# A change to a kernel

A Trainium2 kernel in raw Bass. Each change is traced through the code before it is run; then its result is given, and at the end why.

## The inputs

From the reference program:

~~~python
D_MODEL = 1024
BATCH = 1
SEQ = 256
DEPTH = 1
HEAD_DIM = 64
N_HEADS_A = D_MODEL // (2 * HEAD_DIM)
N_HEADS_B = D_MODEL // (2 * HEAD_DIM)
WIDTH_A = N_HEADS_A * HEAD_DIM
WIDTH_B = N_HEADS_B * HEAD_DIM
MIX_WIDTH = WIDTH_A + WIDTH_B
N_IDX_HEADS = 8
IDX_DIM = 64
TOPK_MAX = 256
D_FF = 2816
N_BUCKETS = 32
MAX_DISTANCE = 128
SPARSE_BLOCK = 32
SB_BLOCK = 128
N_SUBLAYERS = 3
N_MOD = 3 * N_SUBLAYERS
EPS = 1e-6
IN_SIZES = [WIDTH_A, WIDTH_A, WIDTH_A, N_IDX_HEADS * IDX_DIM, IDX_DIM, N_IDX_HEADS,
            WIDTH_B, WIDTH_B, WIDTH_B]
IN_COLS = sum(IN_SIZES)
IN_SPLITS = list(np.cumsum(IN_SIZES)[:-1])
FOURIER_GROUPS = 4
FOURIER_WIDTH = D_MODEL // 2
FOURIER_GROUP_DIM = FOURIER_WIDTH // FOURIER_GROUPS
MLA_HEADS = 8
QK_NOPE_DIM = 64
QK_ROPE_DIM = 32
V_HEAD_DIM = (D_MODEL // 2) // MLA_HEADS
Q_LORA_RANK = 384
KV_LORA_RANK = 256
Q_BLOCK = 128
ROPE_THETA = 10000.0
NORM_EPS = 1e-6
N_ADA = 9
SPLIT_1 = FOURIER_WIDTH
SPLIT_2 = SPLIT_1 + Q_LORA_RANK
def setup_inputs(seed=0):
    out = dict(first_inputs(seed))
    for name, value in second_inputs(seed + 1).items():
        if name != "x":
            out[name + "_2"] = value
    return out
def setup_inputs(seed=0):
    import zlib
    import numpy as np
    out = dict(_drawn_inputs(seed))
    spreads = {}
    factors = {'g_out_a': 5.218,
     'g_out_b': 5.179,
     'ada_b_2': 4.914,
     'ffn1_norm_2': 8.0,
     'mix_norm_2': 8.0,
     'q_norm_2': 8.0,
     'w_q_up_2': 8.0,
     'kv_norm_2': 8.0,
     'w_kv_up_2': 3.713,
     'w_mla_out_2': 3.765,
     'ffn2_norm_2': 55.033,
     'final_norm_2': 8.753}
    for name, (base, spread) in spreads.items():
        noise = np.random.default_rng([zlib.crc32(name.encode()), seed]).standard_normal(out[name].shape)
        drawn = base * np.exp(spread * noise) if base else spread * noise
        out[name] = __import__('jax').numpy.asarray(drawn.astype(out[name].dtype))
    for name, factor in factors.items():
        out[name] = (out[name] * factor).astype(out[name].dtype)
    return out
~~~

## The kernel

This version passes the check below. Parts that the changes do not touch are left out, as marked.

~~~python
import itertools
from contextlib import ExitStack
import concourse.bass as bass
from concourse import mybir
F32 = mybir.dt.float32
F32R = mybir.dt.float32r
I32 = mybir.dt.int32
ALU = mybir.AluOpType
ACT = mybir.ActivationFunctionType
AX = mybir.AxisListType
P = 128
D = 1024
S = 256
T = S // P
KD = D // P
# ... lines 16 to 18 left out
NB = 512
PIECE = 2048
LO_CUT = 1408
OUT_CUT = 704
H = 8
HALF = H // 2
DH = 64
Q = 32
CAUSAL = 384
# ... lines 28 to 42 left out
def program(nc, a, out):
    ctx = ExitStack()
    with ctx:
        def sb(name, shape, dt=F32):
            return ctx.enter_context(nc.sbuf_tensor(name, shape, dt))
        def sem(name):
            return ctx.enter_context(nc.semaphore(name))
# ... lines 50 to 55 left out
        nT_hi, nT_lo = nT_both[:, :, 0, :], nT_both[:, :, 1, :]
# ... lines 57 to 74 left out
        ident = sb("ident", [P, P])
        ones = sb("ones", [P, P])
# ... lines 77 to 79 left out
        mod_col = sb("mod_col", [P, 6, 2, KD])
        c_in = sb("c_in", [P, 2, KD])
        c_act = sb("c_act", [P, 2, KD])
# ... lines 83 to 90 left out
        ps = ctx.enter_context(nc.psum_tensor("ps", [P, 8, NB], F32))
# ... lines 92 to 113 left out
        first_at = [slots[0:8], slots[8:10] + slots[0:6]]
# ... lines 115 to 153 left out
        raw_loaded = [sem(f"raw_loaded{s}") for s in range(4)]
        hi_ready = [sem(f"hi_ready{s}") for s in range(4)]
        lo_ready = [sem(f"lo_ready{s}") for s in range(4)]
        w_used = [sem(f"w_used{s}") for s in range(4)]
        small_loaded = sem("small_loaded")
        rel_loaded = sem("rel_loaded")
        x_loaded = sem("x_loaded")
# ... lines 161 to 163 left out
        c_ready = sem("c_ready")
        vec_tr = sem("vec_tr")
        vec_ready = sem("vec_ready")
        toe_mm = sem("toe_mm")
        toe_sb = sem("toe_sb")
# ... lines 169 to 175 stand in the diff
        ada_done = [sem(f"ada_done{s}") for s in range(2)]
        pick_ready = sem("pick_ready")
        folded = sem("folded")
        fold_mm = sem("fold_mm")
        gate_vecs = sem("gate_vecs")
# ... lines 181 to 187 stand in the diff
        y_ready = sem("y_ready")
        gated_first = sem("gated_first")
        n_tr = sem("n_tr")
# ... lines 191 to 193 left out
        n_hi = sem("n_hi")
        n_lo = sem("n_lo")
# ... lines 196 to 201 left out
        gate_mm, g_rest, g_sum, u_rest, u_sum = map(sem, ["gate_mm", "g_rest", "g_sum", "u_rest", "u_sum"])
        row_mm, row_silu, row_tr = map(sem, ["row_mm", "row_silu", "row_tr"])
# ... lines 204 to 208 left out
        ki_ready, ki_tr, kiT_ready = map(sem, ["ki_ready", "ki_tr", "kiT_ready"])
        kwT_out, kw_tr = map(sem, ["kwT_out", "kw_tr"])
        idx_mm, idx_relu, idx_acc = map(sem, ["idx_mm", "idx_relu", "idx_acc"])
        score_causal, sel_ready, mask_ready = map(sem, ["score_causal", "sel_ready", "mask_ready"])
        z_mm, z_out, z_abs, z_ln, u_ready, u_masked = map(sem, ["z_mm", "z_out", "z_abs", "z_ln", "u_ready", "u_masked"])
        r_mm, r_out, loga_ready, a_exp, a_masked, ob_mm, ob_out = map(
            sem, ["r_mm", "r_out", "loga_ready", "a_exp", "a_masked", "ob_mm", "ob_out"])
        l_mm, l_out, lmax_ready, p_exp, p_tr, pT_out, oa_mm, oa_out = map(
            sem, ["l_mm", "l_out", "lmax_ready", "p_exp", "p_tr", "pT_out", "oa_mm", "oa_out"])
        osq_done = sem("osq_done")
        pT_dve = sem("pT_dve")
# ... lines 220 to 226 stand in the diff
        qkT_odd = sem("qkT_odd")
        ya_out, yb_out = map(sem, ["ya_out", "yb_out"])
        s_mm, smax_ready, s_exp, s_scaled, s_tr, sT_out, om_mm = map(
            sem, ["s_mm", "smax_ready", "s_exp", "s_scaled", "s_tr", "sT_out", "om_mm"])
        om_split_hi, om_split_lo = map(sem, ["om_split_hi", "om_split_lo"])
        top_found, top_taken, o_ready, ob_ready = map(sem, ["top_found", "top_taken", "o_ready", "ob_ready"])
# ... lines 233 to 242 left out
        ffn_w = {
            "F0": (a["w_ffn_gate"][0, 0], a["w_ffn_up"][0, 0], a["w_ffn_down"][0, 0]),
            "F1": (a["w_ffn_gate"][0, 1], a["w_ffn_up"][0, 1], a["w_ffn_down"][0, 1]),
            "F2": (a["ffn1_w_gate_2"][0], a["ffn1_w_up_2"][0], a["ffn1_w_down_2"][0]),
            "F3": (a["ffn2_w_gate_2"][0], a["ffn2_w_up_2"][0], a["ffn2_w_down_2"][0]),
        }
        NORM = {"F0": 0, "M1": 1, "F1": 2, "F2": 3, "M2": 4, "F3": 5, "end": 6}
        w1, w2 = a["w_ada"][0], a["ada_w_2"][0]
        ada_steps = {
            "F0": [(w1, 2 * D, 3 * D, 0), (w1, 5 * D, 3 * D, 0)],
            "F1": [(w1, 8 * D, D, 0), (w2, 0, 3 * D, 1)],
# ... lines 254 to 260 stand in the diff
            "F1": [(ADA, 1, 0, 3), (ADA + D, 1, 1, 3)],
            "F2": [(0, 1, 3, 4), (D, 1, 4, 4)],
            "F2 late": [(ADA, 1, 6, 5), (ADA + D, 1, 7, 5)],
        }
        fold_gates = {"F0": [0], "F0 late": [1], "F1": [0, 1], "F2 late": [0], "F3": [0]}
        b1, b2 = a["b_ada"][0], a["ada_b_2"][0]
        gates = {
            "F0": [(0, b1[2 * D:3 * D], 0, a["g_post"][0, 0], 0.5), (ADA, b1[5 * D:6 * D], 1, a["g_post"][0, 1], 1.0)],
            "F1": [(0, b1[8 * D:9 * D], 0, a["g_post"][0, 2], 0.5), (ADA + 2 * D, b2[2 * D:3 * D], 0, None, 0.5)],
            "F2": [(2 * D, b2[5 * D:6 * D], 1, None, 1.0)],
            "F3": [(0, b2[8 * D:9 * D], 0, None, 0.5)],
        }
        n_gates = {"F0": 0, "F1": 2, "F2": 4, "F3": 5}
# ... lines 274 to 290 stand in the diff
        w_out = a["w_out"][0].rearrange("(k p) n -> p k n", p=P)
        w_out2 = a["w_out_2"][0].rearrange("(k p) n -> p k n", p=P)
        GROUPS1 = [("vb", 3144), ("qi", 1536), ("qb", 2120), ("kb", 2632), ("ka", 512), ("qa", 0), ("va", 1024)]
# ... lines 294 to 302 left out
        for stage, after in AFTER.items():
# ... lines 304 to 309 left out
        PAIRS = KD // 2
        ON_ACT = [(0, 0, 0), (0, 1, 0), (0, 1, 1), (1, 0, 0), (1, 0, 1), (1, 1, 0), (1, 1, 1)]
        ALL_PAIRS = [(t, p) for t in range(T) for p in range(PAIRS)]
        HALF_PAIRS = [(t, 2 * half + p) for half in range(2) for t in range(T) for p in range(2)]
        NORMS = ["F0", "M1", "O1", "F1", "F2", "M2", "O2", "F3"]
        TRB = {"F0": 0, "M1": 8, "O1": 16, "F1": 20, "F2": 28, "M2": 36, "O2": 44, "F3": 48}
        def pairs_of(f):
# ... lines 317 to 323 stand in the diff
                return [(j, i) for j in range(4) for i in range(2)]
            return [(t, pair, i) for t, pair in pairs_of(f) for i in range(2) if (t, pair, i) not in on_act(f)]
        def pair_count(f, t, pair):
            return TRB[f] + pairs_of(f).index((t, pair)) + 1
        def acts_to(f):
            return sum(len(on_act(g)) for g in NORMS[:NORMS.index(f)])
        def n_base(f):
            return sum(len(on_dve(g)) for g in NORMS[:NORMS.index(f)])
# ... lines 332 to 338 left out
        def h_parts(f):
            return (NC + 1) * FFN.index(f)
        def squares(f, t):
            return 1 + t if f == "F0" else T + 4 * (NORM[f] - 1) + 2 * t + 2
        def raw(s, n=PIECE):
            return e_raw[:, 0:n] if s == SLOT_E else w_raw[:, s, 0:n]
        def hi(s, n=PIECE):
            return e_hi[:, 0:n] if s == SLOT_E else w_hi[:, s, 0:n]
        def lo(s, n=PIECE):
# ... lines 348 to 361 stand in the diff
                e.wait_ge(s, v)
        def gate_up(f, half, c):
            first = isinstance(c, int) and c == 0
            if half:
                if first:
                    return FIRST_B[f], B0[f] if FIRST_B[f] == SLOT_B else D0[f]
                return SLOT_B, c + (B0[f] if FIRST_B[f] == SLOT_B else B0[f] - 1)
            if first:
                return SLOT_E, E0[f]
            return SLOT_A, c + (A0[f] - 1)
# ... lines 372 to 402 left out
        def used(e, piece):
            e.wait_ge(w_used[piece[0]], piece[1] + 1)
# ... lines 405 to 414 left out
        def rms_ready(e, name):
            e.wait_ge(rms_done, RMS.index(name) + 1)
# ... lines 417 to 419 left out
        def probs_ready(e, h):
            if h in PT_DVE:
                e.wait_ge(pT_dve, PT_DVE.index(h) + 1)
            else:
                e.wait_ge(pT_out, [g for g in range(H) if g not in PT_DVE].index(h) + 1)
# ... lines 425 to 431 left out
        def _(sp):
            def raw_free(s, use):
                wait(sp, lo_ready[s], use)
                settle(use)
            def settle(v):
                if not isinstance(v, int):
                    sp.sem_inc(sp_settled, 1)
            def load(s, use, parts):
                raw_free(s, use)
                for dst, src in parts:
                    sp.dma_start(dst, src).then_inc(raw_loaded[s], 16)
# ... lines 443 to 447 left out
            def load_gu(f, half, c):
                wg, wu, _ = ffn_w[f]
                s, use = gate_up(f, half, c)
                dst = raw(s).rearrange("p (k g n) -> p k g n", g=2, n=FC)
                raw_free(s, use)
                for g, w in enumerate((wg, wu)):
                    src = w.rearrange("(k p) n -> p k n", p=P)[:, 4 * half:4 * half + 4, bass.ds(c * FC, FC)]
                    sp.dma_start(dst[:, :, g, :], src).then_inc(raw_loaded[s], 16)
            def load_down(f, c):
# ... lines 457 to 460 left out
                for j in range(2):
                    sp.dma_start(dst[:, j], src[:, bass.ds(c * 2 + j, 1), :].rearrange("p a n -> p (a n)")
                                 if not isinstance(c, int) else src[:, c * 2 + j, :]).then_inc(raw_loaded[s], 16)
            def load_ada(f, half, j):
                if half >= len(ada_steps[f]):
                    return
                w, c0, n, _ = ada_steps[f][half]
                src = w.rearrange("(p j) n -> p j n", j=KD)
                wait(sp, ada_done[half], j + n_ada[f])
                settle(j)
                sp.dma_start(ada_raw[:, half, 0:n], src[:, bass.ds(j, 1), c0:c0 + n].rearrange("p a n -> p (a n)")
# ... lines 472 to 478 stand in the diff
                    load_gu(f, 1, 1)
                wait(sp, h_done, 2 * NORM[f])
                def chunk(c):
# ... lines 482 to 484 left out
                    load_gu(f, 0, c + 1)
# ... lines 486 to 500 left out
                if f == "F0":
                    sp.wait_ge(vec_tr, 1)
                else:
                    sp.wait_ge(gate_small, n_gates[f])
                if f == "F0":
                    sp.dma_start(gki[:], a["g_kidx"].broadcast_to([P, DH])).then_inc(small_loaded, 16)
                    sp.dma_start(freq[:], a["inv_freq"].broadcast_to([P, 16])).then_inc(small_loaded, 16)
                    sp.dma_start(pos_i[:], a["positions_2"].rearrange("a (t p) -> p (a t)", p=P), allow_slow_non_contiguous=True)\
                        .then_inc(small_loaded, 16)
                for i, (_, b, _, post, _) in enumerate(gates[f]):
                    sp.dma_start(gate_in[:, 0, i, :], b.rearrange("(r q) -> r q", q=Q)).then_inc(gate_vecs, 16)
                    if post is not None:
                        sp.dma_start(gate_in[:, 1, i, :], post.rearrange("(r q) -> r q", q=Q)).then_inc(gate_vecs, 16)
# ... lines 514 to 520 left out
            def load_first(half, j):
                dst = first_at[half][j].rearrange("p (m n) -> p m n", n=NB)
                cols = src[:, j, 0:2 * D].rearrange("p (m n) -> p m n", n=D)[:, :, half * NB:(half + 1) * NB]
                sp.dma_start(dst, cols).then_inc(first_loaded[j], 16)
            for j in range(4):
                load_first(0, j)
            for t in range(T):
                sp.dma_start(x_res[:, t, :], a["x"][0, t * P:(t + 1) * P, :]).then_inc(x_loaded, 16)
# ... lines 529 to 543 stand in the diff
            def group1(g, half):
                load_k4(*piece1(half, g), w_in, 4 * half, GROUPS1[g][1], NB)
            wkv = a["w_kv_up_2"][0].rearrange("(k p) n -> p k n", p=P)
            def load2(name):
                s, use = piece2(name)
                if name == "kv_up":
                    dst = raw(s).rearrange("p (k n) -> p k n", n=D)
# ... lines 551 to 568 left out
            for i in range(1, len(GROUPS1)):
                for half in (1, 0):
                    group1(i, half)
                if i == KI + 1:
                    sp.wait_ge(n_lo, TRB["M1"] + 2 * PAIRS)
                    pitch, rows = H * CAUSAL, P // H
                    for p0 in range(0, P, rows):
                        skew = bass.AP(toe_dram.tensor, toe_dram.offset + P - 1 - p0, [[pitch - 1, rows], [CAUSAL, H], [1, S]])
                        sp.dma_start(bias[p0:p0 + rows, :, :], skew).then_inc(bias_loaded, 16)
            for h, n in ((1, 0), (1, 1), (0, 0), (0, 1)):
                load_k4(*out1[h, n], w_out, 4 * h, n * NB, NB)
            sp.wait_ge(oa_mm, 1)
# ... lines 581 to 586 left out
            sp.wait_ge(h_done, 2 * NORM["M2"])
            sp.dma_start(dft[:], a["dft_s"].rearrange("(k p) n -> p k n", p=P)).then_inc(dft_loaded, 16)
            sp.dma_start(dftd[:], a["dft_d"].rearrange("p (k n) -> p k n", n=P)).then_inc(dft_loaded, 16)
            for name in ORDER2[4:]:
                load2(name)
                if name == "out 0 1":
                    sp.wait_ge(om_mm, H // 2)
                    load_gu("F3", 0, 0)
            load_gu("F3", 1, 0)
            nothing = lambda: None
# ... lines 597 to 603 stand in the diff
            sp.wait_ge(out_stored, 16 * T)
        @block.gpsimd
        def _(pool):
            pool.memset(ones[:], 1.0).then_inc(pool_step, 1)
            pool.memset(minus_half[:], -0.5).then_inc(pool_step, 1)
            pool.wait_ge(pool_step, 2)
            pool.affine_select(out=ident[:], in_=ones[:], compare_op=ALU.is_equal, fill=0.0, base=0,
# ... lines 611 to 613 left out
            def rms(name, dst, ss, s, v, more=None):
                pool.wait_ge(s, v)
                if more is None:
                    pool.tensor_scalar(ss, ss, EPS, None, ALU.add).then_inc(pool_step, 1)
                else:
                    pool.tensor_scalar(ss, ss, more, EPS, ALU.add, ALU.add).then_inc(pool_step, 1)
# ... lines 620 to 683 left out
        def _(act):
            copy = lambda o, i: act.activation(o, i, ACT.Copy)
            def split_hi(s, use, n=PIECE):
                act.wait_ge(raw_loaded[s], use * 32 + 32)
                wait(act, w_used[s], use)
                copy(hi(s, n), raw(s, n)).then_inc(hi_ready[s], 1)
# ... lines 690 to 699 left out
            def norm_hi(f, t, pairs):
                for j in pairs:
                    cols = slice(t * P, (t + 1) * P)
                    mine = [i for i in range(2) if (t, j, i) in on_act(f)]
                    if mine:
                        act.wait_ge(n_tr, pair_count(f, t, j))
                        for i in mine:
                            k = 2 * j + i
                            act.activation(nT[:, k, cols], norm_at(f, t, j, i), ACT.Identity,
                                           scale=mod_col[:, NORM[f], 0, k:k + 1], bias=mod_col[:, NORM[f], 1, k:k + 1]).then_inc(n_act, 1)
                    cols_ready(act, f, t, j)
                    copy(nT_hi[:, 2 * j:2 * j + 2, cols], nT[:, 2 * j:2 * j + 2, cols]).then_inc(n_hi, 1)
# ... lines 712 to 743 left out
            def body(f, c, extra=None):
# ... lines 745 to 755 left out
                if wide(f, c):
                    act.wait_ge(gate_mm, wide_at(f, c))
                    act.wait_ge(h_ready, c + i)
                    copy(sil[:], ps[:, 0:2, S:2 * S]).then_inc(g_rest, 1)
# ... lines 760 to 763 left out
                    copy(h_act[:], ps[:, 2:4, S:2 * S]).then_inc(u_rest, 1)
# ... lines 765 to 771 left out
            def row_silu_out(f):
                i = FFN.index(f)
                act.wait_ge(row_mm, STAGES.index(f) + 1)
# ... lines 775 to 777 left out
            def ffn(f, next_e=None, next_b=None, n=PIECE):
# ... lines 779 to 787 left out
                act.wait_ge(h_ready, NC * (FFN.index(f) + 1))
                for j in range(2):
                    copy(nT_hi[:, j, :], h_act[:, j, :]).then_inc(ht_hi, 1)
                if next_b:
                    split_hi(*next_b, n)
            def load_c(i):
                act.dma_start(c_in[:, i, :], a[("c", "c_2")[i]].rearrange("a (p j) -> (a p) j", j=KD)).then_inc(c_loaded, 16)
            def silu_c(i):
                act.wait_ge(c_loaded, 16 * i + 16)
                act.activation(c_act[:, i], c_in[:, i], ACT.Silu).then_inc(c_ready, 1)
# ... lines 798 to 804 left out
            )):
                at = 0
                for name, n in rows:
                    v = a[name]
                    v = v.rearrange("a b n -> (a b n)") if len(v.shape) == 3 else v.rearrange("a n -> (a n)")
                    act.dma_start(vec_rows[at:at + n, blk, :], v.rearrange("(r q) -> r q", q=P)).then_inc(small_loaded, 16)
                    at += n
            load_c(1)
            act.wait_ge(toe_mm, 1)
            copy(toe_rows, ps[:, 0, 0:CAUSAL]).then_inc(toe_sb, 1)
            for t in range(T):
                norm_square("F0", t)
            silu_c(1)
# ... lines 818 to 833 stand in the diff
                used(act, piece1(0, g))
                for b in range(2):
                    copy(qkT[:, i, 2 * b:2 * b + 2, :],
                         ps[:, 2 * (g % 2) + b, :].rearrange("p (k n) -> p k n", n=S)).then_inc(grp_out, 1)
            def row_group(g, i):
                used(act, piece1(0 if g else 1, g))
                for t in range(T):
                    copy(v_row[:, i, t, :], ps[:, 2 * (g % 2) + t, :]).then_inc(grp_out, 1)
# ... lines 842 to 1017 left out
        def _(dve):
            steps = [0]
            def link(ins):
                steps[0] += 1
                ins.then_inc(dve_step, 1)
                dve.wait_ge(dve_step, steps[0])
            def split_lo(s, use, n=PIECE):
                dve.wait_ge(hi_ready[s], use + 1)
                dve.tensor_tensor(lo(s, n), raw(s, n), hi(s, n).bitcast(F32), ALU.subtract).then_inc(lo_ready[s], 1)
# ... lines 1027 to 1036 left out
            def norm_cols(f, t, pair):
                cols = mod_col[:, NORM[f]]
                dve.wait_ge(n_tr, pair_count(f, t, pair))
                for i in range(2):
                    if (t, pair, i) in on_act(f):
                        continue
                    k = 2 * pair + i
                    dve.tensor_scalar(nT[:, k, t * P:(t + 1) * P], norm_at(f, t, pair, i),
                                      cols[:, 0, k:k + 1], cols[:, 1, k:k + 1], ALU.mult, ALU.add).then_inc(n_ready, 1)
            def norm_lo(f, t, pair):
                k, c = slice(2 * pair, 2 * pair + 2), slice(t * P, (t + 1) * P)
                dve.wait_ge(n_hi, pair_count(f, t, pair))
                dve.tensor_tensor(nT_lo[:, k, c], nT[:, k, c], nT_hi[:, k, c].bitcast(F32), ALU.subtract).then_inc(n_lo, 1)
# ... lines 1050 to 1061 left out
            def mods_out(f):
                dve.wait_ge(fold_mm, FOLDS.index(f) + 1)
                for i, (_, blk, m, r) in enumerate(fold_cols.get(f, [])):
                    kind = 1 if m % 3 == 0 else 0
                    for a in range(P // Q):
                        rows = slice(a * Q, (a + 1) * Q)
# ... lines 1068 to 1074 left out
            def gate_out(group, i):
                f = group.split()[0]
                _, _, _, post, factor = gates[f][i]
# ... lines 1078 to 1089 left out
            def ada(f, half, j):
                if half >= len(ada_steps[f]):
                    return
                _, _, n, blk = ada_steps[f][half]
# ... lines 1094 to 1147 left out
            def ffn(f, next_e=None):
# ... lines 1149 to 1162 left out
                for j in range(2):
                    dve.wait_ge(ht_hi, NC + h_parts(f) + j)
                    dve.tensor_tensor(nT_lo[:, j, :], h_act[:, j, :], nT_hi[:, j, :].bitcast(F32), ALU.subtract).then_inc(ht_lo, 1)
# ... lines 1166 to 1174 left out
            def updated(stage, t, n):
                v = slice(n * NB, (n + 1) * NB)
                if stage in POST:
                    ins = dve.scalar_tensor_tensor(x_res[:, t, v], y_row[:, t, v], stat[:, 10 + t:11 + t], x_res[:, t, v],
                                                   ALU.mult, ALU.add)
                else:
                    ins = dve.tensor_tensor(x_res[:, t, v], x_res[:, t, v], y_row[:, t, v], ALU.add)
# ... lines 1182 to 1193 left out
            def second_residual(stage, between):
                dve.wait_ge(gated_first, STAGES.index(stage) + 1)
# ... lines 1196 to 1206 left out
            def boundary(stage, next_b=None):
# ... lines 1208 to 1210 left out
                residual(stage)
                if next_b:
                    lo_rest(next_b[0], LO_CUT)
# ... lines 1214 to 1220 stand in the diff
                    link(gated(stage, 1, 0))
                    updated(stage, 1, 0)
                    dve.wait_ge(h_half, 2 * NORM[f])
                    dve.tensor_tensor(gained_x(1, 0, NB), x_res[:, 1, n0], last_gain[:, n0], ALU.mult).then_inc(gained, 1)
                    link(gated(stage, 1, 1))
# ... lines 1226 to 1248 left out
            def vectors():
                dve.wait_ge(vec_tr, 1)
                for b in range(2):
                    dve.tensor_copy(vec_col[:, b, 0:VECS[b]], ps[:, 7, b * P:b * P + VECS[b]]).then_inc(vec_ready, 1)
# ... lines 1253 to 1259 left out
            dve.wait_ge(c_ready, 1)
            first_sums = first_acc.rearrange("p m n -> p (m n)")
            def first_rows(half, js):
                for j in js:
                    dve.wait_ge(first_loaded[j], 16 * (half + 1))
                    row, c = first_at[half][j], c_act[:, 0, j:j + 1]
# ... lines 1266 to 1275 stand in the diff
                k = slice(4 * half, 4 * half + 4)
                group = f"first {half}"
                dve.wait_ge(fold_mm, FOLDS.index(group) + 1)
                for g in range(P // Q):
                    rows = slice(g * Q, (g + 1) * Q)
                    last = dve.tensor_tensor(mod_col[rows, 0, 1::-1, k],
                                             ps[rows, fold_bank(group), g:Q:P // Q].rearrange("p (m k) -> p m k", k=4),
                                             vec_col[rows, 0, 0:2 * KD].rearrange("p (m k) -> p m k", k=KD)[:, :, k], ALU.add)
# ... lines 1284 to 1321 stand in the diff
            split_lo(*piece1(1, 1))
            used(dve, ki_piece)
            dve.tensor_copy(kwT, ps[0:72, 4, 0:S]).then_inc(kwT_out, 1)
            split_lo(*piece1(0, 1))
            dve.wait_ge(kw_tr, 1)
            for t in range(T):
                link(dve.tensor_copy(kw_row[:, t, :], ps[:, 5, t * 72:t * 72 + 72]))
                link(dve.tensor_scalar(wi[:, t * H:(t + 1) * H], kw_row[:, t, 64:72], (H * DH) ** -0.5, None, ALU.mult))
            link(dve.scalar_tensor_tensor(ki2[:, :, 0:DH], kw_row[:, :, 0:DH], 1.0 / DH, kw_row[:, :, 0:DH], ALU.mult, ALU.mult))
            dve.tensor_reduce(stat[:, 12:14], ki2[:, :, 0:DH], AX.X, ALU.add).then_inc(ki_sq, 1)
# ... lines 1332 to 1345 left out
            for h in range(H):
                dve.wait_ge(idx_relu, h + 1)
                for t in (1, 0):
# ... lines 1349 to 1352 left out
                    else:
                        dve.wait_ge(idx_acc, 2 * h)
                        dve.scalar_tensor_tensor(score[:, cols], relu[:, h % 4, cols], w, score[:, cols],
                                                 ALU.mult, ALU.add).then_inc(idx_acc, 1)
# ... lines 1357 to 1635 left out
        def _(pe):
# ... lines 1637 to 1640 left out
            def weights(s, use):
                pe.wait_ge(lo_ready[s], use + 1)
            def norm_transposes(f, t, pairs=range(PAIRS)):
                for pair in pairs:
                    if f != "F0" and t == 0:
                        if pair < 2:
                            pe.wait_ge(y_ready, 4 * NORM[f] + pair + 1)
                    elif pair % 2 == 0:
                        pe.wait_ge(y_ready, 4 * NORM[f] + 2 * t + pair // 2 + 1)
                    b = norm_bank(f, t, pair)
                    if f != "F0" and t and b in (4, 5):
                        cols_ready(pe, f, 0, b - 4)
                    for i in range(2):
                        k = 2 * pair + i
                        last = pe.transpose(norm_at(f, t, pair, i), y_row[:, t, k * P:(k + 1) * P], ident[:])
                    last.then_inc(n_tr, 1)
# ... lines 1657 to 1659 left out
            def row_group(s, out_banks, n, first_norm=None, k_at=None, nk=4, x=None, start=None, stop=None, tiles=range(T), ks=None):
                for k in ks or range(nk):
                    kk = k_at + k
                    norm_waits(first_norm, tiles, kk)
                    for t in tiles:
                        xh, xl = x or (nT_hi, nT_lo)
                        last = mm3(out_banks[t], xh[:, kk, t * P:(t + 1) * P], xl[:, kk, t * P:(t + 1) * P],
                                   hi(s)[:, k * n:(k + 1) * n], lo(s)[:, k * n:(k + 1) * n],
                                   start=(k == 0 and bool(start)), stop=(k == nk - 1 and bool(stop)))
                return last
# ... lines 1670 to 1686 left out
            def gate_up_half(f, half, c, mid=None, each=None):
                s, use = gate_up(f, half, c)
                weights(s, use)
                if not wide(f, c):
                    col_group(s, half, 2 if isinstance(c, int) and c == 1 else 0, mid=mid, mid_at=2, each=each).then_inc(w_used[s], 1)
                    return
                for blocks in ((range(2), range(2, 4)) if half else (range(4),)):
                    for k, i in itertools.product(range(4), blocks):
                        cols = slice(k * NB + i * P, k * NB + (i + 1) * P)
                        pe.matmul(ps[:, i, :], hi(s)[:, cols], nT_both[:, 4 * half + k].rearrange("p a n -> p (a n)"),
                                  start=(half == 0 and k == 0), stop=False, skip_group_check=True)
                    for k in range(4):
                        kk = 4 * half + k
                        for i in blocks:
                            cols = slice(k * NB + i * P, k * NB + (i + 1) * P)
                            last = pe.matmul(ps[:, i, 0:S], lo(s)[:, cols], nT_hi[:, kk, :], start=False, stop=(kk == KD - 1),
                                             skip_group_check=True)
                    if half and blocks[0] == 0:
                        last.then_inc(gate_mm, 1)
                last.then_inc(w_used[s], 1)
# ... lines 1707 to 1755 left out
            def last_tile(pieces):
                for n in range(2):
                    for (s, use), (xh, xl), is_last in zip(pieces, ((hT_hi, hT_lo), (nT_hi, nT_lo)), (False, True)):
# ... lines 1759 to 1761 left out
                        if n:
                            last.then_inc(w_used[s], 1)
                    if n == 0:
                        last.then_inc(out_bank, 1)
            def first_tile(f, s, o, n, half, pairs):
                for pair in pairs:
                    blocks = [(2 * pair + i, slice((2 * pair + i - 4 * half) * n, (2 * pair + i - 4 * half + 1) * n)) for i in range(2)]
                    pe.wait_ge(n_hi, pair_count(f, 0, pair))
# ... lines 1770 to 1772 left out
                    pe.wait_ge(n_lo, pair_count(f, 0, pair))
# ... lines 1774 to 1776 left out
            def first_rows(f, pieces, n, banks):
                for t in range(T):
                    if t == 0:
                        norm_transposes(f, t)
                    for half, (s, use) in enumerate(pieces):
                        weights(s, use)
                        o = [ps[:, b, 0:n] for b in banks]
                        if t:
                            row_group(s, o, n, f, 4 * half, start=(half == 0), stop=(half == 1), tiles=(t,)).then_inc(w_used[s], 1)
                            continue
                        if half:
                            first_tile(f, s, o[0], n, 1, [2])
                            norm_transposes(f, 1)
                        last = first_tile(f, s, o[0], n, half, [3] if half else [0, 1])
                    if t == 0:
                        last.then_inc(row_mm, 1)
            def row_transposes(f):
                pe.wait_ge(h_ready, NC * FFN.index(f) + 1)
# ... lines 1795 to 1798 left out
            def sum_folds(f):
                pe.wait_ge(folded, folded_to(f))
                n = len(fold_cols.get(f, []))
                if n:
                    last = pe.matmul(ps[:, fold_bank(f), 0:n * Q], pick,
# ... lines 1804 to 1806 left out
                last.then_inc(fold_mm, 1)
            def first_fold(half):
# ... lines 1809 to 1846 stand in the diff
                if f == "F0":
                    opening()
                else:
                    first_rows(f, [gate_up(f, half, 0) for half in range(2)], NB, [row_bank(f, t) for t in range(T)])
                    body(f, 1, mid=lambda: row_transposes(f))
                with pe.Fori(2, NC - 2) as c:
                    body(f, c)
# ... lines 1854 to 1876 stand in the diff
            def group_half(g, half, mid=None):
                s, use = piece1(half, g)
                weights(s, use)
                col_group(s, half, 2 * (g % 2), None, 1 if g >= KI else 0, mid).then_inc(w_used[s], 1)
            def value_half(g, half):
                s, use = piece1(half, g)
                weights(s, use)
                row_group(s, [ps[:, 2 * (g % 2) + t, :] for t in range(T)], NB, None, 4 * half,
                          start=(half == 1), stop=(half == 0)).then_inc(w_used[s], 1)
# ... lines 1886 to 1892 left out
            last.then_inc(w_used[ki_piece[0]], 1)
# ... lines 1894 to 1910 left out
            for h in range(H):
# ... lines 1912 to 1916 left out
                pe.matmul(ps[:, 4 + h % 4, S:CAUSAL], q[:, 0:P], k[:, 0:P], start=True, stop=True,
                          skip_group_check=True).then_inc(idx_mm, 1)
# ... lines 1919 to 1925 left out
            for h in range(H):
# ... lines 1927 to 1932 left out
                pe.matmul(ps[:, 4 + h % 4, S:CAUSAL], k[:, P:S], q[:, P:S], start=True, stop=True,
                          skip_group_check=True).then_inc(z_mm, 1)
# ... lines 1935 to 1938 left out
            for h in range(H):
# ... lines 1940 to 1947 left out
                pe.matmul(b[:, P:S], ones[:], e_sb[:, h, S:CAUSAL], start=False, stop=True,
                          skip_group_check=True).then_inc(r_mm, 1)
            def logits(heads):
                for h in heads:
# ... lines 1952 to 1957 left out
                    pe.matmul(ps[:, 4 + h % 4, S:CAUSAL], q[:, 0:P], k[:, 0:P], start=True, stop=True,
                              skip_group_check=True).then_inc(l_mm, 1)
# ... lines 1960 to 2223 left out
~~~

## The check

Each version is built for the chip and then run in the instruction-level simulator with its race detector on. The run must end, and the outputs must be finite and agree with the reference within bounds. A version can fail by a data race, a semaphore race, a deadlock, NaN or inf, wrong values, a read of memory that it has not written, or a refusal by the build. The simulator fills memory that was never written with NaN and refuses most reads of bytes that still belong to an earlier tile.

## Change 1, to the kernel above

~~~diff
--- before.py
+++ after.py
@@ -169,7 +169,8 @@
         toe_stored = sem("toe_stored")
         bias_loaded = sem("bias_loaded")
         rel_ready = sem("rel_ready")
-        first_sum, first_mods = map(sem, ["first_sum", "first_mods"])
+        first_sum, first_mods, first_hi, first_lo = map(
+            sem, ["first_sum", "first_mods", "first_hi", "first_lo"])
         gained = sem("gained")
         first_loaded = [sem(f"first_loaded{i}") for i in range(KD)]
         ada_loaded = [sem(f"ada_loaded{s}") for s in range(2)]
@@ -181,7 +182,6 @@
         gate_small = sem("gate_small")
         gate_stored = sem("gate_stored")
         gate_loaded = [sem(f"gate_loaded{s}") for s in range(2)]
-        last_loaded = sem("last_loaded")
         sq_done = sem("sq_done")
         ki_sq = sem("ki_sq")
         rms_done = sem("rms_done")
@@ -220,7 +220,7 @@
         q_scaled = sem("q_scaled")
         dft_loaded, cu_mm, cu_out, f_mm, f_sin, f_out, f_hi, f_lo = map(
             sem, ["dft_loaded", "cu_mm", "cu_out", "f_mm", "f_sin", "f_out", "f_hi", "f_lo"])
-        trig_arg, trig_done, trig_ready = map(sem, ["trig_arg", "trig_done", "trig_ready"])
+        trig_arg, trig_done = map(sem, ["trig_arg", "trig_done"])
         lat_sq, lat_ready, lat_tr, lat_out, lat_hi, lat_lo = map(
             sem, ["lat_sq", "lat_ready", "lat_tr", "lat_out", "lat_hi", "lat_lo"])
         up_out, qk_ready, qk_tr, qkT_out = map(sem, ["up_out", "qk_ready", "qk_tr", "qkT_out"])
@@ -254,7 +254,7 @@
             "F2": [(w2, 3 * D, 3 * D, 1), (w2, 6 * D, 2 * D, 1)],
             "F3": [(w2, 8 * D, D, 1)],
         }
-        FOLDS = ["first 0", "rows 1", "first 1", "F0", "F0 late", "F1", "F2", "F2 late", "F3"]
+        FOLDS = ["first 0", "rows 0", "first 1", "rows 1", "F0", "F0 late", "F1", "F2", "F2 late", "F3"]
         fold_cols = {
             "F0": [(D, 0, 3, 1), (2 * D, 0, 4, 1)],
             "F0 late": [(4 * D, 0, 6, 2), (5 * D, 0, 7, 2)],
@@ -274,17 +274,16 @@
         n_vecs = {"F0": 4, "F1": 7, "F2": 8, "F3": 9}
         gate_uses = {"F0": (0, 1), "M1": (1, 1), "F1": (0, 2), "F2": (0, 3), "M2": (1, 2), "F3": (0, 4)}
         def fold_bank(group):
-            if group in FOLDS[:3]:
-                return (1, 4, 5)[FOLDS.index(group)]
+            if group in FOLDS[:4]:
+                return (0, 1, 5, 4)[FOLDS.index(group)]
             return 7 if group.endswith("late") else 3
         def gate_bank(group):
             return 6 if group.endswith("late") else 2
         n_ada = {"F0": 0, "F1": 8, "F2": 16, "F3": 24}
-        ON_DVE = [[0, 1, 2, 3, 4, 5, 6, 7], [0, 1, 4, 5, 6, 7]]
-        ON_PE = [2, 3]
+        ON_DVE = [0, 1, 2, 3]
+        ON_PE = [4, 5, 6, 7]
         def folded_to(group):
-            i = FOLDS.index(group)
-            return i + 1 if i == 0 else i
+            return len([g for g in FOLDS[:FOLDS.index(group) + 1] if not g.startswith("rows")])
         gain_at = {1: (0, 80), 2: (0, 88), 3: (1, 72), 4: (1, 80), 5: (1, 88)}
         w_in = a["w_in"][0].rearrange("(k p) n -> p k n", p=P)
         w_in2 = a["w_in_2"][0].rearrange("(k p) n -> p k n", p=P)
@@ -317,7 +316,7 @@
             return HALF_PAIRS if f == "F0" else ALL_PAIRS
         def on_act(f):
             if f == "F0":
-                return [(t, pair, i) for t, pair in HALF_PAIRS[:6] for i in range(2)]
+                return [(0, pair, i) for pair in (0, 2) for i in range(2)]
             return [] if f in ("O1", "O2") else ON_ACT
         def on_dve(f):
             if f in ("O1", "O2"):
@@ -348,14 +347,14 @@
             return e_lo[:, 0:n] if s == SLOT_E else w_lo[:, s, 0:n]
         def norm_bank(f, t, pair):
             if f == "F0":
-                return 4 + t + 2 * (pair // 2)
+                return ((2, 5, 4, 6), (5, 3, 7, 7))[t][pair]
             if f in ("F1", "F3"):
                 return ((4, 5, 6, 7), (2, 3, 4, 5))[t][pair]
             return ((4, 5, 2, 3), (6, 7, 4, 5))[t][pair]
         def norm_at(f, t, pair, i):
             if f != "F0" and (t, pair, i) == (0, 0, 1):
                 return ps[:, 1, 0:P]
-            at = (2 * (pair % 2) if f == "F0" else 0) + i
+            at = (2 if f == "F0" and (t, pair) in ((1, 0), (0, 2), (1, 3)) else 0) + i
             return ps[:, norm_bank(f, t, pair), at * P:(at + 1) * P]
         def wait(e, s, v):
             if not (isinstance(v, int) and v <= 0):
@@ -472,7 +471,7 @@
                              if not isinstance(j, int) else src[:, j, c0:c0 + n]).then_inc(ada_loaded[half], 16)
             def ffn_loads(f, next_e, next_b):
                 if f == "F0":
-                    sp.wait_ge(first_sum, KD + len(ON_DVE[1]))
+                    sp.wait_ge(first_sum, 2 * len(ON_DVE))
                     sp.wait_ge(fold_mm, FOLDS.index("rows 1") + 1)
                 else:
                     load_gu(f, 0, 1)
@@ -529,15 +528,20 @@
             for j in range(4, KD):
                 load_first(0, j)
             load_gu("F0", 0, 0)
+            load_gu("F0", 0, 1)
+            for j in range(2):
+                sp.wait_ge(first_sum, j + 1)
+                load_first(1, j)
             sp.wait_ge(toe_sb, 1)
             sp.dma_start(toe_dram.rearrange("(p n) -> p n", p=P), toe_rows).then_inc(toe_stored, 16)
-            for j in range(KD):
-                sp.wait_ge(first_sum, j + 1)
+            for j in range(2, KD):
+                if j in ON_DVE:
+                    sp.wait_ge(first_sum, j + 1)
+                else:
+                    sp.wait_ge(fold_mm, FOLDS.index("rows 0") + 1)
                 load_first(1, j)
-                if j == 1:
-                    load_gu("F0", 0, 1)
             load_gu("F0", 1, 0)
-            sp.wait_ge(first_sum, KD + 2)
+            sp.wait_ge(first_sum, len(ON_DVE) + 2)
             load_gu("F0", 1, 1)
             load_down("F0", 0)
             load_gu("F0", 0, 2)
@@ -597,7 +601,7 @@
             ffn_loads("F3", nothing, nothing)
             sp.wait_ge(lo_ready[SLOT_E], E0["F3"] + 1)
             sp.dma_start(last_gain, a["final_norm_2"].rearrange("(a n) -> a n", a=1).broadcast_to([P, D]))\
-                .then_inc(last_loaded, 16)
+                .then_inc(x_loaded, 16)
             for t in range(T):
                 sp.wait_ge(y_ready, 24 + 2 * t + 1)
                 sp.dma_start(out[0, t * P:(t + 1) * P, :], y_row[:, t, :]).then_inc(out_stored, 16)
@@ -818,16 +822,16 @@
             for t in range(T):
                 rms_ready(act, f"F0 {t}")
                 act.activation(y_row[:, t, :], x_res[:, t, :], ACT.Copy, scale=stat[:, 8 + t:9 + t]).then_inc(y_ready, 2)
-            split_hi(*gate_up("F0", 0, 0))
             for half in range(2):
+                s, use = gate_up("F0", half, 0)
                 act.wait_ge(first_mods, half + 1)
-                for t in range(T):
-                    if half and t:
-                        split_hi(*gate_up("F0", 1, 1))
-                    norm_hi("F0", t, range(2 * half, 2 * half + 2))
-                if half == 0:
-                    split_hi(*gate_up("F0", 0, 1))
-                    split_hi(*gate_up("F0", 1, 0))
+                norm_hi("F0", 0, [2 * half])
+                act.wait_ge(raw_loaded[s], use * 32 + 32)
+                copy(hi(s)[:, 0:D], raw(s)[:, 0:D]).then_inc(first_hi, 1)
+                norm_hi("F0", 0, [2 * half + 1])
+                copy(hi(s)[:, D:PIECE], raw(s)[:, D:PIECE]).then_inc(hi_ready[s], 1)
+                norm_hi("F0", 1, [2 * half, 2 * half + 1])
+                split_hi(*gate_up("F0", half, 1))
             ffn("F0", piece1(0, 0), piece1(1, 0))
             boundary("F0")
             def transposed_group(g, i):
@@ -1214,7 +1218,7 @@
                 if f != "end":
                     gated(stage, 1, 0).then_inc(gated_first, 1)
                 if f == "end":
-                    dve.wait_ge(last_loaded, 16)
+                    dve.wait_ge(x_loaded, 16 * T + 16)
                     dve.wait_ge(h_done, 2 * NORM[f] - 1)
                     dve.tensor_tensor(gained_x(0, 0, D), x_res[:, 0, :], last_gain, ALU.mult).then_inc(gained, 1)
                     n0, n1 = slice(0, NB), slice(NB, D)
@@ -1266,10 +1270,10 @@
                     if j == 0:
                         dve.tensor_scalar(first_sums, row, c, None, ALU.mult).then_inc(first_sum, 1)
                         continue
-                    dve.wait_ge(first_sum, KD * half + ON_DVE[half].index(j))
+                    dve.wait_ge(first_sum, len(ON_DVE) * half + j)
                     dve.scalar_tensor_tensor(first_sums, row, c, first_sums, ALU.mult, ALU.add).then_inc(first_sum, 1)
             def first_fold(half):
-                dve.wait_ge(first_sum, KD * half + len(ON_DVE[half]))
+                dve.wait_ge(first_sum, len(ON_DVE) * (half + 1))
                 dve.tensor_reduce(folds[:, half, :], first_sums.rearrange("p (r q) -> p r q", q=Q), AX.X, ALU.add,
                                   apply_transpose=True).then_inc(folded, 1)
             def first_folded(half):
@@ -1284,38 +1288,40 @@
                 link(last)
             def first_out(half):
                 k = slice(4 * half, 4 * half + 4)
-                if half:
-                    link(dve.tensor_tensor(mod_col[:, 0, 1::-1, k], mod_col[:, 0, 1::-1, k],
-                                           ps[:, fold_bank("rows 1"), 0:KD].rearrange("p (m k) -> p m k", k=4), ALU.add))
+                dve.wait_ge(fold_mm, FOLDS.index(f"rows {half}") + 1)
+                link(dve.tensor_tensor(mod_col[:, 0, 1::-1, k], mod_col[:, 0, 1::-1, k],
+                                       ps[:, fold_bank(f"rows {half}"), 0:KD].rearrange("p (m k) -> p m k", k=4), ALU.add))
                 dve.scalar_tensor_tensor(mod_col[:, 0, 0, k], mod_col[:, 0, 0, k], 1.0,
                                          vec_col[:, 0, 72 + 4 * half:76 + 4 * half], ALU.add, ALU.mult).then_inc(first_mods, 1)
-            first_rows(0, range(0, 6))
+            def first_split(half):
+                s, use = gate_up("F0", half, 0)
+                a, b = 2 * half, 2 * half + 1
+                dve.wait_ge(first_mods, half + 1)
+                norm_cols("F0", 0, b)
+                norm_cols("F0", 1, a)
+                norm_lo("F0", 0, a)
+                norm_cols("F0", 1, b)
+                dve.wait_ge(first_hi, half + 1)
+                dve.tensor_tensor(lo(s)[:, 0:D], raw(s)[:, 0:D], hi(s)[:, 0:D].bitcast(F32), ALU.subtract).then_inc(first_lo, 1)
+                norm_lo("F0", 0, b)
+                dve.wait_ge(hi_ready[s], use + 1)
+                dve.tensor_tensor(lo(s)[:, D:PIECE], raw(s)[:, D:PIECE], hi(s)[:, D:PIECE].bitcast(F32), ALU.subtract)\
+                    .then_inc(lo_ready[s], 1)
+                norm_lo("F0", 1, a)
+                norm_lo("F0", 1, b)
+                split_lo(*gate_up("F0", half, 1))
+            first_rows(0, ON_DVE)
+            first_fold(0)
             vectors()
             dve.wait_ge(vec_ready, 2)
-            first_rows(0, range(6, KD))
-            first_fold(0)
             first_folded(0)
             first_out(0)
-            split_lo(*gate_up("F0", 0, 0))
-            norm_lo("F0", 0, 0)
-            first_rows(1, [0])
-            norm_lo("F0", 0, 1)
-            first_rows(1, [1])
-            norm_lo("F0", 1, 0)
-            norm_lo("F0", 1, 1)
-            split_lo(*gate_up("F0", 0, 1))
-            first_rows(1, ON_DVE[1][2:])
+            first_split(0)
+            first_rows(1, ON_DVE)
             first_fold(1)
             first_folded(1)
             first_out(1)
-            split_lo(*gate_up("F0", 1, 0))
-            dve.wait_ge(first_mods, 2)
-            for pair in (2, 3):
-                norm_lo("F0", 0, pair)
-                norm_cols("F0", 1, pair)
-            for pair in (2, 3):
-                norm_lo("F0", 1, pair)
-            split_lo(*gate_up("F0", 1, 1))
+            first_split(1)
             ffn("F0", piece1(0, 0))
             boundary("F0", piece1(1, 0))
             split_lo(*ki_piece, KD * 72)
@@ -1809,38 +1815,55 @@
                 group = f"first {half}"
                 pe.wait_ge(folded, folded_to(group))
                 pe.matmul(ps[:, fold_bank(group), 0:Q], pick, folds[:, half, :], start=True, stop=True).then_inc(fold_mm, 1)
+            def first_row(half, j):
+                pe.wait_ge(first_loaded[j], 16 * (half + 1))
+                for k in range(KD):
+                    last = pe.matmul(ps[:, fold_bank(f"rows {half}"), k:k + 1], first_at[half][j][:, k * P:(k + 1) * P],
+                                     c_act[:, 0, j:j + 1], start=(j == ON_PE[0] and k == 0), stop=(j == ON_PE[-1]),
+                                     skip_group_check=True)
+                    if k == KD - 1 and j == ON_PE[-1]:
+                        last.then_inc(fold_mm, 1)
+                    yield
             def first_row_sums():
-                for j in ON_PE:
-                    pe.wait_ge(first_loaded[j], 32)
-                    for k in range(KD):
-                        last = pe.matmul(ps[:, fold_bank("rows 1"), k:k + 1], first_at[1][j][:, k * P:(k + 1) * P],
-                                         c_act[:, 0, j:j + 1], start=(j == ON_PE[0] and k == 0), stop=(j == ON_PE[-1]),
-                                         skip_group_check=True)
-                        if j == ON_PE[-1] and k == KD - 1:
-                            last.then_inc(fold_mm, 1)
-                        yield
-                first_fold(1)
-                yield
+                for j in ON_PE[:-1]:
+                    yield from first_row(1, j)
             def opening():
-                o = [ps[:, t, :] for t in range(T)]
-                row_sums = first_row_sums()
+                row_sums, called = first_row_sums(), itertools.count()
+                def between():
+                    if next(called) >= 8:
+                        for _ in range(3):
+                            next(row_sums, None)
                 for half in range(2):
                     s, use = gate_up("F0", half, 0)
-                    weights(s, use)
-                    for t in range(T):
-                        for k in range(4):
-                            last = row_group(s, o, NB, "F0", 4 * half, start=(half == 0), stop=(half == 1), tiles=(t,), ks=[k])
-                            if half == 0 and t:
-                                if k == 3:
-                                    last.then_inc(w_used[s], 1)
-                                for _ in range(3):
-                                    next(row_sums)
-                        if half and t == 0:
-                            last.then_inc(row_mm, 1)
+                    o = [ps[:, t, :] for t in range(T)]
+                    for part in range(2):
+                        pair = 2 * half + part
+                        if part:
+                            pe.wait_ge(hi_ready[s], use + 1)
+                        else:
+                            pe.wait_ge(first_hi, half + 1)
+                        for x, ready in ((nT_hi, n_hi), (nT_lo, n_lo)):
+                            pe.wait_ge(ready, pair_count("F0", 0, pair))
+                            for k in (2 * part, 2 * part + 1):
+                                pe.matmul(o[0], x[:, 4 * half + k, 0:P], hi(s)[:, k * NB:(k + 1) * NB],
+                                          start=(half == 0 and k == 0 and ready is n_hi), stop=False, skip_group_check=True)
+                    for k in range(4):
+                        if k == 0:
+                            pe.wait_ge(first_lo, half + 1)
+                        if k == 2:
+                            weights(s, use)
+                        last = pe.matmul(o[0], nT_hi[:, 4 * half + k, 0:P], lo(s)[:, k * NB:(k + 1) * NB],
+                                         start=False, stop=(half == 1 and k == 3), skip_group_check=True)
+                    if half:
+                        last.then_inc(row_mm, 1)
+                    row_group(s, o, NB, "F0", 4 * half, start=(half == 0), stop=(half == 1), tiles=(1,)).then_inc(w_used[s], 1)
                     if half == 0:
-                        gate_up_half("F0", 0, 1, each=lambda: next(row_sums, None))
-                    else:
-                        last.then_inc(w_used[s], 1)
+                        gate_up_half("F0", 0, 1, each=between)
+                        for _ in row_sums:
+                            pass
+                        first_fold(1)
+                        for _ in first_row(1, ON_PE[-1]):
+                            pass
                 gate_up_half("F0", 1, 1, mid=lambda: row_transposes("F0"))
                 downs("F0", 1)
             def ffn(f):
@@ -1854,23 +1877,30 @@
                 body(f, NC - 2)
                 body(f, NC - 1, first=lambda: sum_folds(f))
                 last_downs(f)
+            def spin(bank, n):
+                for _ in range(n):
+                    pe.matmul(ps[:, bank, 0:P], ident[:], ones[:], start=True, stop=True, skip_group_check=True)
             pe.wait_ge(const_ready, 2)
             pe.wait_ge(rel_ready, 1)
             pe.matmul(ps[:, 0, 0:CAUSAL], rel_bc[0:BUCKETS].rearrange("p r h -> p (r h)"), onehot[0:BUCKETS, :],
                       start=True, stop=True).then_inc(toe_mm, 1)
+            spin(2, 12)
             pe.wait_ge(small_loaded, SMALL)
             for b in range(2):
                 last = pe.transpose(ps[:, 7, b * P:b * P + VECS[b]], vec_rows[0:VECS[b], b, :], ident[0:VECS[b], 0:VECS[b]])
             last.then_inc(vec_tr, 1)
             pe.wait_ge(pick_ready, 1)
             pe.wait_ge(toe_sb, 1)
-            for t in range(T):
-                norm_transposes("F0", t, range(2))
-            norm_transposes("F0", 0, range(2, PAIRS))
+            pe.wait_ge(c_ready, 1)
             first_fold(0)
-            pe.wait_ge(vec_ready, 2)
-            norm_transposes("F0", 1, range(2, PAIRS))
-            pe.wait_ge(c_ready, 1)
+            for j, (t, half) in zip(ON_PE, ((0, 0), (1, 0), (0, 1), (1, 1))):
+                if (t, half) == (1, 1):
+                    pe.wait_ge(vec_ready, 2)
+                norm_transposes("F0", t, range(2 * half, 2 * half + 2))
+                for _ in first_row(0, j):
+                    pass
+            pe.wait_ge(first_mods, 1)
+            spin(0, 5)
             ffn("F0")
             def group_free(g):
                 wait(pe, grp_out, 2 * (g - 1))
~~~

### Trace

1. Hunks in order.
   - `first_hi`, `first_lo` are added; `last_loaded`, `trig_ready` go.
   - FOLDS becomes first 0, rows 0, first 1, rows 1. Their banks are 0, 1, 5, 4.
   - ON_DVE is rows 0..3 and ON_PE rows 4..7, for both halves.
   - on_act for F0 shrinks to pairs 0 and 2 of tile 0. F0's norm banks and offsets change.
   - SP waits and the load order in the opening change. The last gain load counts on `x_loaded`.
   - ACT, DVE and PE openings are rewritten in half pieces. `spin` matmuls are added.

2. Names and counts. Two semaphores leave and two enter. No printed line still uses either removed name. F0 on_act has 4 entries, in ACT's order (0,0),(0,2). on_dve has (0,1),(1,0),(1,1),(0,3),(1,2),(1,3), and `first_split` issues b of tile 0, a of tile 1, b of tile 1, which is that order. `norm_lo` runs (0,a),(0,b),(1,a),(1,b), matching pair_count 1..4 and 5..8, as do the transposes and `norm_hi`.

3. `x_loaded`: two loads give 32 and the gain load gives 48. DVE waits `16 * T + 16` = 48, which only all three can meet. The third is issued after `lo_ready[SLOT_E]` of F3, long after x was used. Closed.

4. fold_mm. PE issues first 0 (1), rows 0 on j=7,k=7 (2), `first_fold(1)` (3), then `first_row(1, 7)` (4). DVE waits 1, 2, 3, 4. `folded_to` gives first 0 → 1 and first 1 → 2. SP waits 2 for rows 0 and 4 for rows 1. All agree with issue order.

5. first_sum. Half 0: j=1 waits 1, j=3 waits 3, fold waits 4. Half 1: j=1 waits 5, j=3 waits 7, fold waits 8. Half 1's j=0 overwrites `first_sums` after fold 0 has read it; DVE has by then passed fold_mm 1, which follows `folded` 1. Ordered.

6. PSUM before the first modulation.
   - toe is in bank 0, read by ACT; PE waits `toe_sb` before fold 0 writes bank 0.
   - `spin(2, 12)` writes bank 2 before its transposes, all on PE.
   - The vectors are in bank 7. PE waits `vec_ready` 2 before (1,2) and (1,3) go to bank 7.
   - Transposes land in 2, 5, 5 at 256, 3, 4 at 256, 6, 7, 7 at 256: no overlap of columns.
   - DVE reads banks 0 and 1 before `first_mods` 1, and PE waits for it before `spin(0, 5)`.
   - The real group in bank 0 begins with start on its first matmul, so spin's data are overwritten.

7. Does fold 1 in bank 5 destroy (0,1) and (1,0)? PE waits `folded` 2, which DVE issues after `norm_cols` for both; the tile 1 row_group already needed their n_hi and n_lo. The data are dead.

8. Does rows 1 in bank 4 destroy (0,2), still unread? Its start clears written bits of the bank. The Trainium skill's PSUM page says only bits are cleared and unwritten bytes keep their data. It writes columns 0..7; (0,2) is at 256..511 and never accumulates again. ACT reads bank 4 only after `first_mods` 2, after DVE read rows 1 at fold_mm 4. During rows 1 no other engine touches bank 4. Closed.

9. Chunk 1 writes banks 2 and 3. The preceding row_group for tile 1 needs pair counts 3 and 4, so ACT's read of bank 2 and DVE's of 5 and 3 are over. In half 1 the same wait reaches count 8 before the chunk and the downs, so banks 4, 6, 7 are free.

10. `opening`. Part 0 waits `first_hi` and uses columns 0..1023 (k=0,1); part 1 waits hi_ready and uses k=2,3. lo uses wait `first_lo`, then weights. n_hi comes before n_lo for each pair. Each slot gets one w_used increment per half; row_mm fires on o[0]'s last product. Terms hi·hi, lo·hi, hi·lo are all present for k=0..7. The interleaved rows 4, 5, 6 are 24 steps; `for _ in row_sums` drains any remainder, and row 7 sets stop. Values stay complete: DVE rows 0..3 plus PE rows 4..7.

11. Raw slots. Half 1 rows go to slots 8, 9, 0..5. Rows 2,3 reuse slots 0,1 after sums 3,4; rows 4,5 reuse slots 2,3, consumed by sum 4; rows 6,7 reuse 4,5 after rows 0. `load_gu("F0", 1, 0)` follows rows 0, so slots 6,7 are spent; (1,1) waits sum 6, so 8,9 are spent, as before. Each first_loaded wait at 16 is passed before its second load is issued.

12. Is `load_gu("F0", 0, 1)` too early? Formerly it came after sum 2, with 8, 9 just loaded, 2..7 unread and 0,1 about to be refilled. Had its raw buffer aliased any of these, the earlier code would have lost data. So no first-row slot is hit.

13. `split_lo(*gate_up("F0", 0, 1))` now precedes `first_rows(1, ...)`; formerly rows 0 and 1 of half 1 (slots 8,9) were consumed first. Does lo of that slot alias slot 8 or 9? The `slots` list is left out. The kept wait before (1,1) and `load_down` suggests those slots lie under raw buffers. Not settled by printed lines, so no fault follows. hi of that slot was already written without any sum wait, which clears it of 8 and 9. lo of the half 1 pieces comes after fold_mm 4.

14. Deadlock. SP holds rows 4..7 until fold_mm 2, which needs the half 0 loads, `folded` 1, `vec_ready` and y_ready, none depending on later SP work. DVE runs `vectors()` before `first_folded(0)`, and PE's vec_tr is earlier still. ACT's `norm_hi` of (0,b) needs DVE's `norm_cols` (0,b), which comes before DVE's first wait on n_hi. ACT's hi for (0,1) needs a load issued early. In half 1, (1,1) may wait on lo or w_used of the first piece; both come from work that does not need (1,1). No cycle.

15. Partial hi copies drop the w_used wait; these are the first uses in F0, when that wait is skipped or zero. `first_split` binds local `a`, `b` only. Spin multiplies fp32 ident by fp32 ones after `const_ready` 2, and ident is made from ones.

16. Forecast: no printed line yields a fault. The riskiest new access is rows 1 in bank 4 beside the live transpose (0,2), closed by ACT's wait on `first_mods`. The residual risk is the hidden slot map of step 13.

Verdict before the run: it passes the check (chance of passing: 77 in 100).

### Result

The version passed the check.

## Why change 1 passed

A near version failed with a semaphore race:

~~~text
SemaphoreRace: SP (I-74) increments semaphore 135:first_loaded0 from 16 to 32 and is not ordered after DVE (I-1809)'s wait for it >= 16, which can be met by SP (I-60) (incremented it to 16) and also by this update: on hardware the wait may pass after either.
~~~

From that version to this one:

~~~diff
--- before.py
+++ after.py
@@ -531,10 +531,11 @@
             load_gu("F0", 0, 1)
             for j in range(2):
+                sp.wait_ge(first_sum, j + 1)
                 load_first(1, j)
             sp.wait_ge(toe_sb, 1)
             sp.dma_start(toe_dram.rearrange("(p n) -> p n", p=P), toe_rows).then_inc(toe_stored, 16)
             for j in range(2, KD):
-                if j - 2 in ON_DVE:
-                    sp.wait_ge(first_sum, j - 1)
+                if j in ON_DVE:
+                    sp.wait_ge(first_sum, j + 1)
                 else:
                     sp.wait_ge(fold_mm, FOLDS.index("rows 0") + 1)
@@ -1893,15 +1894,10 @@
             pe.wait_ge(c_ready, 1)
             first_fold(0)
-            for j in ON_PE[:2]:
+            for j, (t, half) in zip(ON_PE, ((0, 0), (1, 0), (0, 1), (1, 1))):
+                if (t, half) == (1, 1):
+                    pe.wait_ge(vec_ready, 2)
+                norm_transposes("F0", t, range(2 * half, 2 * half + 2))
                 for _ in first_row(0, j):
                     pass
-            norm_transposes("F0", 0, range(2))
-            for j in ON_PE[2:]:
-                for _ in first_row(0, j):
-                    pass
-            norm_transposes("F0", 1, range(2))
-            norm_transposes("F0", 0, range(2, PAIRS))
-            pe.wait_ge(vec_ready, 2)
-            norm_transposes("F0", 1, range(2, PAIRS))
             pe.wait_ge(first_mods, 1)
             spin(0, 5)
~~~

The easiest place to break is the second use of each `first_loaded[j]`. SP's `load_first(0, j)` brings it to 16, and `load_first(1, j)` brings it to 32. The second load's increments must be ordered after the consumer's wait for 16, or after the first load's increments, which that wait counts.

This version puts `sp.wait_ge(first_sum, j + 1)` before `load_first(1, j)` for j = 0..3. DVE gives sum j + 1 only after its own wait on `first_loaded[j]`. Rows 4..7 belong to PE, and their reloads wait for the fold_mm count of "rows 0". That is 2, given by the last matmul of row 7, after PE has passed all four waits for 16.

The near version issued rows 0 and 1 with no wait. The message names row 0: SP raises `first_loaded0` from 16 to 32, not ordered after DVE's wait for 16. Its other waits followed the buffer being refilled: rows 2 and 3 waited for sums 1 and 2, rows 4 and 5 for sums 3 and 4. Those guard slots 0..3, but not the semaphores of rows 2..5, so the same race is likely there (not run). Rows 0 and 1 go to fresh slots 8 and 9, so data safety asked for no wait.

The deciding rule, that a wait must not be meetable by an unordered later increment, comes from the message.

On a chip. No chip run of this version is shown, and a pass in the simulator leaves that open.

The trace in hindsight. The forecast was right. Step 11 decided it: "Each first_loaded wait at 16 is passed before its second load is issued", which recounts as sums 1..4 for rows 0..3 and fold_mm 2 for rows 4..7. Steps 4 and 5 supply those counts, and both recount correctly. Steps 12, 13 and 15 rested on the left-out slot map and use counts. Step 13 left the lo slot open, and its remark about hi says nothing of lo. The pass settles in the simulator that neither the early `load_gu("F0", 0, 1)` nor the moved `split_lo` meets a live row. It also settles that the shared use of bank 4 in step 8 is accepted there.

To carry over. When a semaphore is reused for a second load into a different buffer, check that the second load is ordered after the consumer's wait for the first count, or after the increments which that wait counts. A wait that only frees the destination buffer may follow another row's consumer.
